# A change to a kernel

A Trainium2 kernel in raw Bass. Each change is traced through the code before it is run; then its result is given, and at the end why.

## The inputs

From the reference program:

~~~python
D_MODEL = 1024
BATCH = 1
SEQ = 512
DEPTH = 2
CHUNK = 64
Q_BLOCK = 128
RMS_EPS = 1e-6
ROPE_THETA = 500000.0
MLA_ROPE_THETA = 10000.0
MACARON_WEIGHT = 0.5
N_MOD = 9
D_FF = 2816
FOX_HEADS = 8
FOX_HD = 64
FOX_GATE_BIAS = 3.0
DSA_HEADS = 8
DSA_HD = 64
DSA_ROT = DSA_HD // 4
IDX_HEADS = 4
IDX_HD = 64
IDX_ROT = IDX_HD // 4
DSA_TOPK_MAX = 256
MLA_HEADS = 8
MLA_NOPE = 128
MLA_ROPE = 64
MLA_V = 128
MLA_Q_LORA = 384
MLA_KV_LORA = 256
MLA_DOWN = MLA_Q_LORA + MLA_KV_LORA + MLA_ROPE
HYB_SIZES = (FOX_HEADS * FOX_HD, FOX_HEADS * FOX_HD, FOX_HEADS * FOX_HD, FOX_HEADS,
             DSA_HEADS * DSA_HD, DSA_HEADS * DSA_HD, DSA_HEADS * DSA_HD,
             IDX_HEADS * IDX_HD, IDX_HEADS, IDX_HD)
HYB_IN = sum(HYB_SIZES)
HYB_OUT = FOX_HEADS * FOX_HD + DSA_HEADS * DSA_HD
N_EVEN = (DEPTH + 1) // 2
N_ODD = DEPTH // 2
D_FF_2 = 4 * D_MODEL
EPS = 1e-6
NEG_BIG = -1e30
M_HEADS = 4
M_DIM = D_MODEL // 16
M_WIDTH = M_HEADS * M_DIM
M_CONV = 4
M_CHUNK = 128
def setup_inputs(seed=0):
    out = dict(first_inputs(seed))
    for name, value in second_inputs(seed + 1).items():
        if name != "x":
            out[name + "_2"] = value
    return out
def setup_inputs(seed=0):
    import zlib
    import numpy as np
    out = dict(_drawn_inputs(seed))
    spreads = {}
    factors = {'norm_g': 5.083,
     'fox_b_f': 3.504,
     'mla_q_norm': 8.0,
     'mla_kv_norm': 8.0,
     'mlstm_norm_g_2': 8.0,
     'diff_q_norm_g_2': 7.515,
     'diff_k_norm_g_2': 7.57,
     'diff_subln_g_2': 4.37,
     'hgrn_lb_param_2': 3.283,
     'hgrn_norm_g_2': 8.0}
    for name, (base, spread) in spreads.items():
        noise = np.random.default_rng([zlib.crc32(name.encode()), seed]).standard_normal(out[name].shape)
        drawn = base * np.exp(spread * noise) if base else spread * noise
        out[name] = __import__('jax').numpy.asarray(drawn.astype(out[name].dtype))
    for name, factor in factors.items():
        out[name] = (out[name] * factor).astype(out[name].dtype)
    return out
~~~

## The kernel

This version passes the check below. Parts that the changes do not touch are left out, as marked.

~~~python
import math
from contextlib import ExitStack
import numpy as np
import concourse.bass as bass
from concourse import mybir
F32 = mybir.dt.float32
F32R = mybir.dt.float32r
I32 = mybir.dt.int32
U32 = mybir.dt.uint32
ALU = mybir.AluOpType
ACT = mybir.ActivationFunctionType
AX = mybir.AxisListType
P = 128
T = 512
NB = T // P
# ... lines 16 to 33 left out
DIFF_H = 4
# ... lines 35 to 52 left out
COFF2, NCONST2 = _offsets(CONSTS2)
# ... lines 54 to 65 left out
        for ch, per in chains:
# ... lines 67 to 77 left out
class Chain:
    def __init__(self, eng, sem):
        self.eng, self.sem, self.n = eng, sem, 0
        self.it, self.per, self.base = None, 0, 0
    def enter(self, per):
        self.base, self.per = self.n, per
# ... lines 84 to 87 left out
    def __call__(self, ins):
        self.n += 1
        ins.then_inc(self.sem, 1)
        self.eng.wait_ge(self.sem, self.n if self.it is None else self.it * self.per + self.n)
# ... lines 92 to 95 left out
        self.cut = 0
# ... lines 97 to 100 left out
        self.wo = False
        self.seen = {}
    def got(self, name, n=1):
        self.seen[name] = self.seen.get(name, 0) + n
        self.eng.wait_ge(self.sems(name), self.seen[name])
# ... lines 106 to 129 left out
XQ, XK, XO, AQ, AK, HQ, HF, HG, GI, GF, XV, AV, HV, SP = 0, 2, 4, 6, 10, 14, 16, 18, 20, 21, 22, 24, 28, 30
def build(nc, x, small, consts, consts2, pos, adab, w, out):
    with ExitStack() as ctx:
        sems = {}
        def s(name):
            if name not in sems:
                sems[name] = ctx.enter_context(nc.semaphore(name))
            return sems[name]
        place = {}
# ... lines 139 to 147 left out
        big = sb("big", [P, 32, T])
        wk = sb("wk", [P, 6, T])
        tabs = sb("tabs", [P, 4, T])
        ring = sb("ring", [P, RING, SLAB])
        S = sb("S", [P, 2, T])
        E = sb("E", [P, 4, T])
        ET = sb("ET", [P, 2, T])
        ada_in = sb("ada_in", [P, 2, DC * 256])
# ... lines 156 to 172 left out
        row_of = sb("row_of", [P, 8], F32R)
        u_lo = over("u_lo", [P, DC, T], "u")
        Z = nc.alloc_sbuf_tensor_at("Z", [P, 4, T], F32, offset=place["rt"])
# ... lines 176 to 181 left out
        big_r = over("big_r", [P, 32, T], "big")
# ... lines 183 to 185 left out
        cst2 = ada_in[:, :, :].rearrange("p a b -> p (a b)")
        gate_raw = cst2[:, NCONST2:NCONST2 + 64 * DEPTH].rearrange("p (l f c j) -> p l f c j", l=DEPTH, f=2, j=4)
        gate_flat = cst2[:, NCONST2:NCONST2 + 64 * DEPTH].rearrange("p (l i) -> p l i", l=DEPTH)
        gate_w = nc.alloc_sbuf_tensor_at("gate_w", [P, DEPTH, GATE_W], F32R, offset=place["ada_in"] + 4 * (NCONST2 + P))
        def gate_weights(l, c):
            return gate_w[:, l, 4 * c:4 * c + P]
        LP = [ctx.enter_context(nc.psum_tensor(f"LP{i}", [P, 2, T], F32)) for i in range(2)]
        XBS = ctx.enter_context(nc.psum_tensor("XB", [P, 4, T], F32))
# ... lines 194 to 201 stand in the diff
            return selw[:, 21 - i:21 - i + rows]
        def halves_of(i):
            return sel40[0:40, i * P:(i + 1) * P]
        def qk_rows(i, r=slice(0, 40)):
            return big[r, 26 + i, :]
        def qk_parts(i, r=slice(0, 40)):
# ... lines 208 to 214 stand in the diff
        def memory_step(n):
            return n % 2, n // 2
        def gate_row(i):
            return big[0:4, (GI, GF)[i], :] if i < 2 else tmp[0:4, (i - 2) // 2, T * (i % 2):T * (i % 2) + T]
        def gate_rest(i):
            return big[32 * i:32 * i + 4, 27 + i, :]
        RQ, RKV = tabs[:, 0, :], tabs[:, 1, :]
        def latent_root(i, b=0, n=NB):
            return st[:, 16 + 4 * i + b:16 + 4 * i + b + n]
        def latent_high(c):
            return big_r[:, KN + c, :] if c < CKV else kv_high[:, c - CKV, :]
        def latent_squares(c):
            return Z[:, c, :] if c < 4 else tmpf[:, 1024:1536]
        AD = tmp[:, :, :].rearrange("p a (b t) -> p (a b) t", t=T)
        OD = [tabs[:, 0:3, :].rearrange("p a b -> p (a b)").rearrange("p (j t) -> p j t", j=2),
              wk[:, 0:3, :].rearrange("p a b -> p (a b)").rearrange("p (j t) -> p j t", j=2)]
        def cc(name, a=0, n=None):
            t, (o, wd) = (cst, COFF[name]) if name in COFF else (cst2, COFF2[name])
            return t[:, o + a:o + (wd if n is None else a + n)]
        rt4 = st[:, 54:58]
        R = tabs[:, 3, :]
# ... lines 236 to 265 left out
        def blk(b):
            return slice(b * P, (b + 1) * P)
        def half(i):
            return slice(64 * (i % 2), 64 * (i % 2) + 64)
# ... lines 270 to 275 left out
        def ffn_order(up, down, ada, more=0):
# ... lines 277 to 292 left out
        for name, n, width, _, two in ORDER:
# ... lines 294 to 337 left out
        def first_ada(eng, a):
            if a < FIRST:
                eng.wait_ge(s(f"ada_first{a}"), 16)
            else:
                eng.wait_ge(s(f"ada_in{a % 2}"), 16)
# ... lines 343 to 345 left out
        def _(sp):
            pl = Place(sp, s)
            def load_ada(a, it):
# ... lines 349 to 354 left out
                sp.dma_start(ada_in[:, a % 2, :], src).then_inc(s(f"ada_in{a % 2}"), 16)
# ... lines 356 to 378 left out
            for name, n, width, _, _ in ORDER:
                n_ada = beside(pl, name)
                if name == consts2_at:
                    sp.wait_ge(s("ada_summed"), N_ADA)
                    sp.dma_start(cst2[:, 0:NCONST2], consts2).then_inc(s("const2_in"), 16)
# ... lines 384 to 408 left out
        def _(pe):
            pl = Place(pe, s)
            def mm(o, lhsT, rhs, start=True, stop=True):
                return pe.matmul(o, lhsT=lhsT, rhs=rhs, start=start, stop=stop)
# ... lines 413 to 496 left out
            def fill_heads(n, times):
                if times and pl.head + n // NB > 1:
                    pe.wait_ge(s("o_taken"), pl.head + n // NB - 1)
# ... lines 500 to 576 left out
            def diff_attention(l, score, val, beside):
                n_units = DIFF_H * NB
                u0, p0, h0 = 2 * l * n_units, pl.prob, pl.head
                for n in range(n_units + 3):
# ... lines 581 to 597 left out
                    if n >= 3:
                        i = n - 3
                        hh, qb = divmod(i, NB)
                        if qb == 0 and h0 + hh >= 2:
                            pe.wait_ge(s("o_taken"), h0 + hh - 1)
# ... lines 603 to 632 left out
            def index_products(first):
# ... lines 634 to 636 left out
                for n in range(first, first + 2):
# ... lines 638 to 640 left out
                    mm(idx_bank(n), big[half(i), IQ + i // 2, blk(qb)],
                       big[half(i), IK, 0:(qb + 1) * P]).then_inc(s("idx_done"), 1)
# ... lines 643 to 677 left out
            def duo_attention(pairs, scores, val, beside=None, wide=False):
                n_steps = pairs * NB
                for n in range(n_steps + 3):
# ... lines 681 to 696 left out
                    if n >= 3:
                        k, (g, qb) = pl.duo + n - 3, divmod(n - 3, NB)
                        if qb == 0 and wide:
                            pe.wait_ge(s("o_taken"), pl.head + 2 * g)
                        elif qb == 0 and pl.head + g >= 2:
                            pe.wait_ge(s("o_taken"), pl.head + g - 1)
# ... lines 703 to 728 left out
            pe.wait_ge(s("o_taken"), pl.head)
# ... lines 730 to 787 left out
            pe.wait_ge(s("o_taken"), pl.head)
# ... lines 789 to 792 left out
            for l in range(DEPTH):
# ... lines 794 to 899 left out
                def memory_scores(n):
                    cp, b = memory_step(n)
                    if n >= 2:
                        pe.wait_ge(s("ms_ready"), u0 + n - 1)
                    for j in range(2):
                        last = mm(LP[(n + 1) % 2][:, j, 0:T - b * P], big[half(j), XK + cp, blk(b)],
                                  big[half(j), XQ + cp, b * P:T])
                    last.then_inc(s("mqk_done"), 1)
# ... lines 908 to 911 left out
                def beside_maps(n):
# ... lines 913 to 925 left out
                    if n == 16:
                        pe.wait_ge(s("em_taken"), l + 1)
                        pl.got("conv_silu", 4)
                        memory_scores(0)
# ... lines 930 to 933 left out
                diff_attention(l, diff_score, lambda hh, b: av[:, b, blk(hh)], beside_maps)
                def weighted(n):
                    cp, b = memory_step(n)
                    pe.wait_ge(s("ms_ready"), u0 + n + 1)
                    sn = (S, ET)[n % 2]
                    for j in range(2):
                        hh = 2 * cp + j
                        mm(XB[cp][half(j), b * P:T], xv[:, b, 64 * hh:64 * hh + 64], sn[:, j, 0:T - b * P],
                           start=b == 0, stop=b == NB - 1)
                    for j in range(2):
                        rows = slice(32 * (2 * cp + j), 32 * (2 * cp + j) + 32)
                        last = mm(XB[2][rows, b * P:T], cc("ones", 0, 32), sn[:, j, 0:T - b * P],
                                  start=b == 0, stop=b == NB - 1)
# ... lines 947 to 986 stand in the diff
                    slot, p = slab % RING, group % 2
                    high, rest = w_high(pl.cut + k, DC * 256), w_lo[:, slot, :]
                    if chunks[0] == 2:
                        pe.wait_ge(s(f"lin_taken{p}"), group // 2)
                        if BESIDE[pl.cut + k]:
                            pe.wait_ge(s("wo_cut"), wo_cuts(pl.cut + k))
                        else:
                            pe.wait_ge(s("w_cut"), normal_cuts(pl.cut + k))
                    for c in chunks:
                        u_high, u_rest = src(c)
                        for f in range(2):
                            o, cols = LP[p][:, f, :], slice(c * 256 + f * P, c * 256 + f * P + P)
                            mm(o, high[:, cols], u_high, start=c == 2, stop=False)
                            mm(o, rest[:, cols], u_high, start=False, stop=False)
# ... lines 1001 to 1007 stand in the diff
                last.then_inc(s("den_cols"), 1)
                out_products(0, range(5, DC))
                pl.got("num_squared")
                for b in range(NB):
                    for cp in range(2):
# ... lines 1013 to 1018 stand in the diff
                    for b in range(NB):
                        for j in range(2):
                            last = mm(XB[2 + cp][half(j), blk(b)], mem_col(cp, j, b).to_broadcast([P, 64]), cc("ident"))
                last.then_inc(s("num_spread"), 1)
                out_products(1, range(6, DC))
                out_products(0, range(2))
                out_products(1, range(2))
                for k in (2, 3):
                    out_products(k, (2, 3, 4, 5, 6, 7, 0, 1))
                pl.cut += WIDTH[f"wo{l}"][0]
                pl.slab += WIDTH[f"wo{l}"][0]
                pl.group += WIDTH[f"wo{l}"][0]
                pl.wo = True
# ... lines 1032 to 1036 left out
        def _(act):
            pl = Place(act, s)
            def f(o, i, fn, **kw):
                return act.activation(o, i, fn, **kw)
            def high(q, it=0):
# ... lines 1042 to 1046 left out
                f(used_part(q, w_high(q, width)), used_part(q, ring[:, slot, 0:width]), ACT.Copy).then_inc(s("w_high"), 1)
            def high_quarter(q, i):
# ... lines 1049 to 1051 left out
                f(quarter(w_high(q, width), i), quarter(ring[:, slot, :], i), ACT.Copy).then_inc(s("wo_high"), 1)
            def high_mixed(name, c, n=1):
                o = mixed_high(name, c)
                if n == 1:
                    f(o, u[:, c, :], ACT.Copy).then_inc(s("mix_high"), 1)
                else:
                    f(big_r[:, AV + c:AV + c + n, :], u[:, c:c + n, :], ACT.Copy).then_inc(s("mix_high"), n)
# ... lines 1059 to 1078 left out
            def high_input(dst, shift=None):
                for c in range(DC):
                    act.wait_ge(s("u_scaled"), pl.tu + c + 1)
                    if shift is None:
                        f(dst[:, c, :], u[:, c, :], ACT.Copy).then_inc(s("u_high"), 1)
# ... lines 1084 to 1087 left out
            def late_chunk(c, gains, twice):
                f(u_hi2[:, c, :], h[:, c, :], ACT.Copy, scale=gains[:, c:c + 1]).then_inc(s("u_high"), 1)
                if c >= 3:
                    act.wait_ge(s("sq_added"), pl.seen.get("sq_added", 0) + c - 2)
                f(square_home(c, True), h[:, c, :], ACT.Square).then_inc(s("h_squared"), 1)
                if twice:
                    if c >= 3:
                        act.wait_ge(s("second_added"), c - 2)
                    f(square_home(c, True, True), h[:, c, :], ACT.Square, scale=sp_("final_g", c)).then_inc(s("seconds"), 1)
# ... lines 1097 to 1104 left out
            def late_rms(gains, per=1, cut_at=(7,), twice=False):
# ... lines 1106 to 1118 left out
                f(rt4, XB[1][:, 0:NB], ACT.Sqrt, scale=1.0 / D, bias=cc("eps")).then_inc(s("rt_ready"), 1)
                pl.norm += 1
                if twice:
                    pl.got("second_mean")
                    f(mean4, mean4, ACT.Sqrt, bias=cc("eps")).then_inc(s("second_root"), 1)
            def hrms(per=1, cut_at=(7,)):
# ... lines 1125 to 1143 left out
                f(rt4, XB[1][:, 0:NB], ACT.Sqrt, scale=1.0 / D, bias=cc("eps")).then_inc(s("rt_ready"), 1)
# ... lines 1145 to 1166 left out
            def angles(k):
                for i in range(4) if k == DC - 1 else ():
                    pl.got("ang_ready")
                    f(tabs[:, i, :], big[:, ANGLES[i], :], ACT.Sin).then_inc(s("tab_ready"), 1)
            def diff_attention(l, beside):
                n_units = DIFF_H * NB
                u0, p0 = 2 * l * n_units, pl.prob
                for n in range(n_units + 2):
# ... lines 1175 to 1183 left out
                    if n >= 2:
# ... lines 1185 to 1188 left out
                        f(ET[:, i % 2, 0:W], XB[3][:, 0:W], ACT.Copy).then_inc(s("pt_done"), 1)
                    beside(n)
                pl.prob += n_units
            def duo_attention(pairs, beside=None, behind=None):
                n_steps = pairs * NB
                for n in range(n_steps + 2):
                    if n >= 2:
# ... lines 1196 to 1200 left out
                        f(pt[:, :, 0:W], LP[1][:, :, 0:W], ACT.Copy).then_inc(s("duo_pt"), 1)
# ... lines 1202 to 1222 left out
            def index_relus(first):
                for n in range(first, first + 2):
                    act.wait_ge(s("idx_done"), n + 1)
                    f(idx_bank(n), idx_bank(n), ACT.Relu, scale=0.125).then_inc(s("idx_relu"), 1)
            def hyb_take(k):
                g, c = pl.group + k, 2 * HYB_ORDER[k]
                act.wait_ge(s("lin_done"), pl.slab + k + 1)
                if c == IK:
# ... lines 1231 to 1236 left out
                    f(big[64:128, IK, :], o[0:64, :], ACT.Copy).then_inc(s(f"lin_taken{g % 2}"), 1)
# ... lines 1238 to 1240 left out
            def gates_and_index(k, it):
# ... lines 1242 to 1246 left out
                if k == 2:
                    pl.got("gate_abs")
                    f(hyb_row(2), hyb_row(2), ACT.Exp, scale=-1.0).then_inc(s("scalar_chain"), 1)
                    pl.got("scalar_chain")
                    f(gate_logs, hyb_row(2), ACT.Ln, bias=1.0).then_inc(s("gate_ln"), 1)
            def take_gates(first, banks):
                for i, bank in enumerate(banks):
                    act.wait_ge(s("cum_spread"), first + i + 1)
                    f(cum_tile(first + i), bank[:, :], ACT.Copy).then_inc(s("cum_taken"), 1)
# ... lines 1256 to 1280 left out
            def latent_square(k, it):
# ... lines 1282 to 1286 left out
                f(o, LP[(first + k) % 2][:, 0:n, :], ACT.Square).then_inc(s("latent_squared"), 1)
            def round_latents(k):
                act.wait_ge(s(f"lin_taken{(first + k) % 2}"), (first + k) // 2 + 1)
                for c in ((0, 1), (2, 3), (4,))[k]:
                    f(latent_high(c), big[:, c, :], ACT.Copy).then_inc(s("latent_high"), 1)
# ... lines 1292 to 1314 left out
            for l in range(DEPTH):
# ... lines 1316 to 1320 left out
                def squares_of(k, it):
                    k += 1
                    if 1 <= k < 5:
                        act.wait_ge(s("lin_done"), pl.slab + k)
                        c = 22 + 2 * ((k - 1) % 2)
                        f(big[:, c:c + 2, :], LP[(first + k) % 2][:, :, :], ACT.Square).then_inc(s("qk_squared"), 1)
                        c = AQ + 2 * k - 2
                        gains = sp_("qn", l) if k < 3 else key_gain(l)
                        f(big[:, c:c + 2, :], LP[(first + k) % 2][:, :, :], ACT.Copy, scale=gains)\
                            .then_inc(s(f"lin_taken{(first + k) % 2}"), 1)
                    if k == 1:
                        f(gate_rest(0), XB[2][64:68, :], ACT.Copy)
                        f(gate_rest(1), XB[2][96:100, :], ACT.Copy).then_inc(s("gates_moved"), 1)
# ... lines 1334 to 1346 left out
                def behind_slab(k):
                    if k == 2:
                        qk_root(0)
                    if k == 4:
                        pl.got("gate_abs")
                        f(gate_row(4), gate_row(4), ACT.Exp, scale=-1.0).then_inc(s("scalar_chain"), 1)
                        pl.got("scalar_chain")
                        f(gate_row(4), gate_row(4), ACT.Ln, bias=1.0).then_inc(s("gate_ln"), 1)
                        qk_root(1)
                    if k == 5:
                        slab_taken(k)
                        f(big[:, SP:SP + 2, :], big[:, HF:HF + 2, :], ACT.Sigmoid, scale=-1.0).then_inc(s("scalar_chain"), 1)
# ... lines 1359 to 1367 left out
                    if k == 7:
                        pl.got("em_log")
                        f(gate_row(0), gate_row(0), ACT.Exp, scale=-1.0).then_inc(s("em_rows"), 1)
# ... lines 1371 to 1386 left out
                def square_head(g, home):
                    act.wait_ge(s("o_taken"), o0 + g + 1)
                    f(home, u[:, 2 + g, :], ACT.Square).then_inc(s("mix_squared"), 1)
                def memory_exp(n):
# ... lines 1391 to 1394 left out
                    for j in range(2):
                        hh = 2 * cp + j
                        f(E[:, 2 * (n % 2) + j, 0:T - b * P], Z[:, hh, b * P:T], ACT.Exp,
                          bias=tokw[:, 4 * b + hh:4 * b + hh + 1]).then_inc(s("me_done"), 1)
                def beside_maps(n):
                    if n == 9:
                        pl.got("h_mix")
                        f(tabs[:, 0:2, :], u[:, 6:8, :], ACT.Square).then_inc(s("mix_squared"), 1)
                        square_head(0, wk[:, 0, :])
                    if n in (10, 12):
                        pl.got("g_ready")
                        f(Z[:, n - 10:n - 8, :], LP[1][:, :, :], ACT.Copy).then_inc(s("g_taken"), 1)
                    if n == 13:
                        square_head(1, wk[:, 1, :])
                    if n == 16:
                        square_head(2, wk[:, 2, :])
                        act.wait_ge(s("probs_done"), pl.prob + DIFF_H * NB - 1)
                        memory_exp(0)
                diff_attention(l, beside_maps)
                act.wait_ge(s("probs_done"), pl.prob)
                memory_exp(1)
                square_head(3, tabs[:, 2, :])
                high_quarter(pl.cut, 0)
# ... lines 1418 to 1438 stand in the diff
                high(pl.cut + 3)
                pl.got("mix_ready")
                high_mixed(f"wo{l}", 0, 2)
                pl.slab += WIDTH[f"wo{l}"][0]
                pl.group += WIDTH[f"wo{l}"][0]
                pl.cut += WIDTH[f"wo{l}"][0]
                late_rms(sp_("norm2", l * DC, DC), 2, (4, 6))
                for part in "ab":
                    g0 = pl.group
                    pl.low += 8
                    def square(k, it):
                        p = (g0 + k) % 2
                        act.wait_ge(s(f"lin_taken{p}"), at((g0 + k) // 2 + 1, it, RING // 2))
                        f(tmp[:, p, :], tmp[:, p, :], ACT.Square).then_inc(s("silu_done"), 1)
                    layer(f"up{l}{part}", square)
                    layer(f"down{l}{part}", last=part == "b")
        @block.gpsimd
        def _(gp):
            pl = Place(gp, s)
            def rest(q, it=0):
                slab, width = CUT_SLABS[q]
                gp.wait_ge(s("w_high"), at(normal_cuts(q), it, RING))
                gp.tensor_tensor(used_part(q, w_lo[:, slab % RING, 0:width]), used_part(q, ring[:, slab % RING, 0:width]),
                                 used_part(q, w_high(q, width)).bitcast(F32), ALU.subtract).then_inc(s("w_cut"), 1)
# ... lines 1463 to 1561 left out
            def rope(k, it):
# ... lines 1563 to 1565 left out
                for c in HYB_TURN[k] if k < len(HYB_TURN) else ():
# ... lines 1567 to 1569 left out
                    gp.tensor_tensor(big[:, 22 + r % 2, :], big[:, c, :], tabs[:, 1, :], ALU.mult).then_inc(s("rope_cos"), 1)
# ... lines 1571 to 1626 left out
        def _(dve):
            pl = Place(dve, s)
            link = Chain(dve, s("vector_chain"))
            tt, ts, stt = dve.tensor_tensor, dve.tensor_scalar, dve.scalar_tensor_tensor
            def ada_acc_(a, it, amid=None, slot=0):
# ... lines 1632 to 1634 left out
                else:
                    dve.wait_ge(s(f"ada_in{a % 2}"), at(16 * (a // 2 - FIRST // 2 + 1), it, 16 * RING // 2))
# ... lines 1637 to 1665 left out
            def take(name, body, before=None):
                n = WIDTH[name][0]
                n_ada = beside(pl, name)
                def one(k, it):
# ... lines 1670 to 1688 left out
            def root_total():
                dve.wait_ge(s("rt_ready"), pl.norm + 1)
                pl.norm += 1
                dve.reciprocal(root4(0, NB), rt4).then_inc(s("rstd_ready"), 1)
            def quarter_rest(q, i):
                slab, width = CUT_SLABS[q]
                pl.got("wo_high")
                ins = tt(quarter(w_lo[:, slab % RING, :], i), quarter(ring[:, slab % RING, :], i),
                         quarter(w_high(q, width), i).bitcast(F32), ALU.subtract)
                if i == 3:
                    ins.then_inc(s("wo_cut"), 1)
            def rest_mixed(name, c):
                pl.got("mix_high")
                tt(u_lo[:, c, :], u[:, c, :], mixed_high(name, c).bitcast(F32), ALU.subtract).then_inc(s("mix_cut"), 1)
# ... lines 1703 to 1734 left out
            def late_input(gains, twice=False):
# ... lines 1736 to 1743 left out
                if twice:
                    link(dve.reciprocal(first4, rt4))
                    link(tt(mean4, first4, first4, ALU.mult))
                    stt(mean4, XB[1][:, NB:2 * NB], 1.0 / D, mean4, ALU.mult, ALU.mult).then_inc(s("second_mean"), 1)
# ... lines 1748 to 1750 left out
                else:
                    dve.reciprocal(root4(0, NB), rt4).then_inc(s("rstd_ready"), 1)
# ... lines 1753 to 1768 left out
            def cut_hidden(k, it, p, first, per, product):
# ... lines 1770 to 1774 left out
                ts(big_r[:, dyn(big, k, it, per, per), :], o, 1.0, None, ALU.mult).then_inc(s("h_high"), 1)
# ... lines 1776 to 1779 left out
            def position_table(i):
# ... lines 1781 to 1789 left out
                for freq, quarter in ((("invf16", 0), ("invf16", 1), ("invf64", 0), ("invf64", 1))[i],):
# ... lines 1791 to 1794 left out
                    link(ts(x2, x2, MAGIC, None, ALU.subtract))
                    link(stt(x1, x2, -C1, x1, ALU.mult, ALU.add))
                    link(stt(x1, x2, -C2, x1, ALU.mult, ALU.add))
                    link(stt(x1, x2, -C3, x1, ALU.mult, ALU.add))
                    link(ts(x1, x1, math.pi / 2 * quarter, -3.1415925, ALU.add, ALU.max))
                    ts(o, x1, 3.1415925, None, ALU.min).then_inc(s("ang_ready"), 1)
                    dve.wait_ge(s("ang_ready"), i + 1)
            def second_block_constants():
                dve.wait_ge(s("const2_in"), 16 * (1 + 2 * DEPTH))
# ... lines 1804 to 1809 stand in the diff
                link(ts(seld, cc("blk64", 0, 46), 0.0, None, ALU.mult))
                for r in (0, 32):
                    link(dve.tensor_copy(seld[:, 6 + r:8 + r], selw[:, 6:8]))
                link(ts(sel40[0:40, :], cc("causal")[0:40, :], 0.0, None, ALU.mult))
                for r in (0, 32):
                    link(dve.tensor_copy(sel40[r:r + 8, :].rearrange("p (i t) -> p i t", t=64),
                                         cc("ident", r, 8)[r:r + 8, :].unsqueeze(2).to_broadcast([8, 8, 64])))
                link(ts(gate_w[:, :, 0:64], gate_flat, 1.0, None, ALU.mult))
                link(tt(gate_w[:, :, 64:128], gate_flat, gate_w[:, :, 0:64].bitcast(F32), ALU.subtract))
# ... lines 1819 to 1824 left out
                for l in range(DEPTH):
                    ins = tt(st[:, 18 + 2 * l:20 + 2 * l], lb[:, 2 * l:2 * l + 2], st[:, 16:18], ALU.subtract)
# ... lines 1827 to 1829 left out
                link(dve.reciprocal(st[:, 28:30], st[:, 26:28]))
# ... lines 1831 to 1848 left out
            def ffn(l, j, up, down):
# ... lines 1850 to 1856 left out
                def add(k, it, p):
                    at_ = dyn(h, k, it, 1, 1)
                    o, g = h[:, at_, :], gate[:, at_]
                    stt(o, LP[p][:, 0:1, :], g, o, ALU.mult, ALU.add).then_inc(s(f"lin_taken{p}"), 1)
# ... lines 1861 to 1904 left out
            def diff_attention(l, dst, lam, beside):
                n_units = DIFF_H * NB
                u0, p0, h0 = 2 * l * n_units, pl.prob, pl.head
                def out_of(g):
                    dve.wait_ge(s("pv_done"), p0 + (g + 1) * NB)
                    dve.tensor_copy(u[:, dst + g, :], LP[0][:, (h0 + g) % 2, :]).then_inc(s("o_taken"), 1)
# ... lines 1911 to 1937 left out
            def duo_attention(pairs, bias, dst, beside=None, wide=False):
                n_steps = pairs * NB
                def out_of(g):
                    dve.wait_ge(s("pv_duo"), pl.duo + (g + 1) * NB)
                    for j in range(2) if wide else ():
                        dve.tensor_copy(u[:, dst + 2 * g + j, :], LP[0][:, j, :]).then_inc(s("o_taken"), 1)
                    if not wide:
                        dve.tensor_copy(u[:, dst + g, :], LP[0][:, (pl.head + g) % 2, :]).then_inc(s("o_taken"), 1)
                for n in range(n_steps + 3):
# ... lines 1947 to 1958 left out
                    if 1 <= n <= n_steps:
# ... lines 1960 to 1962 left out
                        link(dve.reciprocal(stat[:, e:e + 2, 3:4], stat[:, e:e + 2, 1:2]))
                        for j in range(2):
                            ts(E[:, e + j, 0:W], E[:, e + j, 0:W], stat[:, e + j, 3:4], None, ALU.mult)\
# ... lines 1966 to 1971 left out
                pl.head += 2 * pairs if wide else pairs
# ... lines 1973 to 1978 left out
            dve.wait_ge(s("bias_in"), 16)
            dve.wait_ge(s("ada_summed"), UP0)
            tt(mod[:, 0:2 * UP0], XB[3][:, 0:2 * UP0], modb[:, 0:2 * UP0], ALU.add).then_inc(s("ada_done"), UP0)
            ffn(0, 0, "gu00", "dn00")
            dve.wait_ge(s("const_in"), 32)
            pl.got("tab_ready", 4)
            link(dve.tensor_reduce(turn_sign, cc("rot16"), AX.X, ALU.add))
            link(ts(tabs[:, 0, :], tabs[:, 0, :], turn_sign, -1.0, ALU.mult, ALU.mult))
            for r in (0, 32):
                link(dve.tensor_copy(row_of[r:r + 32, :], cc("ident", r, 8)[r:r + 32, :]))
            mod_in(0, 1)
            def gates_high():
                r40, g = slice(0, 40), pl.group + 1
                dve.wait_ge(s(f"lin_taken{g % 2}"), g // 2 + 1)
                link(ts(hyb_row(0), big[r40, GT, :], sp_("foxb")[r40, :], None, ALU.add))
                link(ts(hyb_row(1), hyb_row(0), 0.0, None, ALU.min))
                stt(hyb_row(2), hyb_row(0), -1.0, hyb_row(0), ALU.mult, ALU.max).then_inc(s("gate_abs"), 1)
            def gates_sum():
                pl.got("gate_ln")
                link(tt(gate_logs, hyb_row(1), gate_logs, ALU.subtract))
                link(dve.tensor_tensor_scan(hyb_row(1), ones_row(slice(0, 40)), gate_logs, 0.0, ALU.mult, ALU.add))
                low = slice(32, 40)
                link(ts(cum_parts[0:40, :], hyb_row(1), 1.0, None, ALU.mult))
                tt(cum_parts[low, :], sq[low, 1, :], cum_parts[low, :].bitcast(F32), ALU.subtract)\
                    .then_inc(s("cum_ready"), 1)
            def index_sums(first):
                for n in range(first, first + 2):
# ... lines 2006 to 2010 left out
                    stt(sc, idx_bank(n), iwc, before, ALU.mult, ALU.add).then_inc(s("idx_used"), 1)
# ... lines 2012 to 2097 left out
            def latent_recip(i):
                pl.got("latent_root")
                dve.reciprocal(latent_root(i), latent_root(i)).then_inc(s("latent_recip"), 1)
# ... lines 2101 to 2104 left out
            def scaled(dst0, tile):
                def body(k, it, p):
                    tt(big[:, dst0 + 2 * k:dst0 + 2 * k + 2, :], LP[p][:, :, :],
                       tile.unsqueeze(1).to_broadcast([P, 2, T]), ALU.mult).then_inc(s(f"lin_taken{p}"), 1)
# ... lines 2109 to 2125 left out
            def values_taken(k, it, p):
                tt(mv[k], LPF[p].rearrange("p (t c) -> p t c", c=256),
                   latent_root(1).unsqueeze(2).to_broadcast([P, NB, 256]), ALU.mult).then_inc(s(f"lin_taken{p}"), 1)
# ... lines 2129 to 2144 left out
            for l in range(DEPTH):
# ... lines 2146 to 2156 left out
                def gates_begin():
                    link(ts(gate_row(3), gate_row(1), sp_("gateb", 2 * l + 1)[r4, :], None, ALU.add))
                    link(ts(gate_row(2), gate_row(3), 0.0, None, ALU.min))
                    stt(gate_row(4), gate_row(3), -1.0, gate_row(3), ALU.mult, ALU.max).then_inc(s("gate_abs"), 1)
# ... lines 2161 to 2171 left out
                def turn_qk(k):
                    g = pl.group - 1 + k
                    dve.wait_ge(s(f"lin_taken{g % 2}"), g // 2 + 1)
                    for i in range(2):
# ... lines 2176 to 2180 left out
                        tt(big[:, c, :], sines, Z[:, r % 2, :], ALU.add).then_inc(s("rope_done"), 1)
# ... lines 2182 to 2216 left out
                def exponents(step):
# ... lines 2218 to 2222 left out
                    tt(X[:, :, 1, :], Bv[:, :, 1, :], ref, ALU.subtract).then_inc(s("x_ready"), 1)
# ... lines 2224 to 2318 left out
                def gate_diagonal(n):
# ... lines 2320 to 2323 left out
                    tt(g, g, cc("tri").unsqueeze(1).to_broadcast([P, 2, P]), ALU.add).then_inc(s("g_diag"), 1)
                def memory_weights(n):
# ... lines 2326 to 2328 left out
                    if n >= 2:
                        dve.wait_ge(s("m_out"), u0 + n - 1)
                    stt((S, ET)[n % 2][:, :, 0:W], LP[(n + 1) % 2][:, :, 0:W], 0.125, E[:, 2 * (n % 2):2 * (n % 2) + 2, 0:W],
# ... lines 2332 to 2341 left out
                        memory_weights(0)
                diff_attention(l, 2, st[:, 50 + l:51 + l], beside_maps)
                link(ts(st[:, 52:53], sp_("subln", l), 1.0 - init, None, ALU.mult))
                pl.got("h_g")
                pl.got("o_sigmoid")
# ... lines 2347 to 2374 stand in the diff
                link(tt(mem_cols, mem_cols, den, ALU.max))
                link(stt(mem_cols, mem_cols, RMS_EPS, mem_cols, ALU.mult, ALU.mult))
                pl.got("num_summed")
                stt(mem_cols, XB[3][:, 0:16], 1.0 / P, mem_cols, ALU.mult, ALU.add).then_inc(s("num_rows"), 1)
                pl.got("num_squared")
                link(stt(u[:, 0:2, :], XBS[:, 0:2, :], sp_("mnorm", l), big[:, XO:XO + 2, :], ALU.mult, ALU.mult))
                pl.got("num_root")
                dve.reciprocal(mem_cols, mem_cols).then_inc(s("num_recip"), 1)
                pl.got("num_spread")
                tt(u[:, 0:2, :], u[:, 0:2, :], XBS[:, 2:4, :], ALU.mult).then_inc(s("mix_ready"), 1)
                pl.got("mix_high", 2)
                tt(u_lo[:, 0:2, :], u[:, 0:2, :], big_r[:, AV:AV + 2, :].bitcast(F32), ALU.subtract)\
# ... lines 2387 to 2390 left out
                take(f"wo{l}", add2, lambda k: squares_before(k, True))
                pl.wo = True
                late_input(sp_("norm2", l * DC, DC))
                def square(k, it, p):
# ... lines 2395 to 2397 left out
                    stt(o, LP[p][:, :, :], 0.0, over_two(R), ALU.max, ALU.mult).then_inc(s(f"lin_taken{p}"), 1)
                    dve.wait_ge(s("silu_done"), at(pl.silu + k + 1, it, RING))
                    ts(big_r[:, dyn(big, k, it, 2, 2), :], o, 1.0, None, ALU.mult).then_inc(s("h_high"), 1)
# ... lines 2401 to 2409 left out
def _const_table(lam):
# ... lines 2411 to 2421 left out
    for name, half in (("rot16", 8), ("rot64", 32)):
# ... lines 2423 to 2438 left out
        same = i[:, None] // (2 * b) == i[None, :] // (2 * b)
        lv.append((same & (i[:, None] // b % 2 == 0) & (i[None, :] // b % 2 == 1)) * 1.0)
    put("levels", np.concatenate(lv, 1))
    for name, rot, theta in (("invf16", 16, 500000.0), ("invf64", 64, 10000.0)):
        half = rot // 2
        f = np.exp(np.float32(-math.log(theta) * 2.0) * np.arange(half, dtype=np.float32) / np.float32(rot))
        col = np.zeros((64, 1), np.float32)
# ... lines 2446 to 2449 left out
    half = 8
# ... lines 2451 to 2459 left out
    for cp in range(2):
        for half in range(2):
# ... lines 2462 to 2477 left out
    def put(name, v, at=0, rows=P):
# ... lines 2479 to 2527 left out
        for i, part in enumerate("ab"):
# ... lines 2529 to 2549 left out
    got = r.results[0]["out"]
    return np.ascontiguousarray(got.transpose(1, 0, 2).reshape(D, T).T)[None]
~~~

## The check

Each version is built for the chip and then run in the instruction-level simulator with its race detector on. The run must end, and the outputs must be finite and agree with the reference within bounds. A version can fail by a data race, a semaphore race, a deadlock, NaN or inf, wrong values, a read of memory that it has not written, or a refusal by the build. The simulator fills memory that was never written with NaN and refuses most reads of bytes that still belong to an earlier tile. The race detector takes semaphore waits and drains, with what follows from them, as order. Queue order serves between TensorE's matmuls and transposes, except in the row-tile case below; on another engine it does not order a compute instruction's write after an earlier compute instruction's read, whatever the distance. It also counts as data races, when nothing orders them, two engines on one PSUM bank and 32-partition quadrant, reads included; two matmuls from different row tiles of one tiling mode into one bank and quadrant; and two Pool instructions in which different Q7 cores both read or both write the same 16 partitions, the cores being counted from each operand's start partition. A wait on an engine's compute instruction covers its earlier compute instructions. Most reads of SBUF or PSUM bytes last written under another tensor's name are refused, padding included.

## Change 1, to the kernel above

~~~diff
--- before.py
+++ after.py
@@ -194,8 +194,14 @@
         XB = [XBS[:, i, :] for i in range(4)]
         LPF = [t[:, :, :].rearrange("p a b -> p (a b)") for t in LP]
         sel40 = nc.alloc_sbuf_tensor_at("sel40", [P, T], F32R, offset=place["ada_in"] + 4 * (NCONST2 + T))
+        ones_at = nc.alloc_sbuf_tensor_at("ones_at", [P, P], F32R, offset=place["ada_in"] + 4 * (NCONST2 + 2 * T + 120))
         selw = cst2[:, NCONST2 + 2 * T:NCONST2 + 2 * T + 32]
         seld = cst2[:, NCONST2 + 2 * T + 32:NCONST2 + 2 * T + 78]
+        selh = cst2[:, NCONST2 + 2 * T + 78:NCONST2 + 2 * T + 114]
+        def strip(b):
+            return slice(32 * b, 32 * b + 32)
+        def head_sums(i):
+            return selh[:, 3 - i:35 - i] if i < DIFF_H else half_sums(i - 2, 32)
         def half_sums(i, rows):
             return seld[:, 6 - 2 * i:6 - 2 * i + rows]
         def full_sums(i, rows):
@@ -208,7 +214,11 @@
             return big_r[r, 29 - i, :]
         def mix_col(i, b=None, n=1):
             return ada_acc[:, 0:32] if b is None else ada_acc[:, 8 * b + i:8 * b + i + n]
+        mix_roots, mix_whole = big[:, GI, 0:P], big[:, GI, P:2 * P]
+        mix_parts = big_r[:, GF, 0:P], big_r[:, GF, P:2 * P]
         em_cols, mem_cols = ada_acc[:, 32:48], ada_acc[:, 48:64]
+        def mix_bank(i):
+            return LP[0][:, 0, :] if i == 5 else XB[3][:, :]
         def mem_col(cp, j, b):
             o = 4 * b + 2 * cp + j
             return mem_cols[:, o:o + 1]
@@ -947,40 +957,41 @@
                     last.then_inc(s("m_out"), 1)
                 def mix_sum(i, square):
                     for b in range(NB):
-                        o = 8 * b + i
-                        if i < DIFF_H:
-                            last = mm(XB[3][:, o:o + 1], square[:, blk(b)], cc("ones", 0, 1))
-                        else:
-                            last = mm(XB[3][:, o:o + 2], square[:, blk(b)], selw[:, 6:8])
+                        last = mm(XB[3][strip(b), 0:P], head_sums(i), square[:, blk(b)], start=i == 4, stop=i == 3)
                     return last
                 def mix_spread(i):
                     if i == 0:
                         pl.got("mix_recip")
-                    else:
+                    elif i < 5:
                         pe.wait_ge(s("mix_scaled"), 6 * l + i)
-                    for b in range(NB):
-                        if i < DIFF_H:
-                            last = mm(XB[3][:, blk(b)], mix_col(i, b).to_broadcast([P, P]), cc("ident"))
-                        for j in range(2) if i >= DIFF_H else ():
-                            last = mm(XB[3][half(j), blk(b)], mix_col(2 * i - 4 + j, b).to_broadcast([P, 64]), cc("ident"))
+                    for b in range(NB) if i < DIFF_H else ():
+                        for part in mix_parts:
+                            r = 32 * b + i
+                            last = mm(mix_bank(i)[:, blk(b)], ones_at[:, r:r + 1].to_broadcast([P, P]), part,
+                                      start=part is mix_parts[0], stop=part is mix_parts[1])
+                    for b in range(NB) if i >= DIFF_H else ():
+                        for j in range(2):
+                            r = 32 * b + 2 * i - 4 + j
+                            last = mm(mix_bank(i)[half(j), blk(b)], cc("ident", r, 1).to_broadcast([P, 64]), mix_whole)
                     last.then_inc(s("mix_spread"), 1)
+                weighted(0)
+                pe.wait_ge(s("o_taken"), pl.head)
+                memory_scores(1)
                 pl.got("mix_squared", 4)
                 for cp in range(2):
-                    mix_sum(4 + 2 * cp, tabs[:, cp, :])
+                    mix_sum(4 + cp, tabs[:, cp, :])
                 for hh in range(3):
                     mix_sum(hh, wk[:, hh, :])
-                pe.wait_ge(s("o_taken"), pl.head)
-                memory_scores(1)
-                weighted(0)
+                memory_scores(2)
+                weighted(1)
                 pl.got("mix_squared")
                 mix_sum(3, tabs[:, 2, :]).then_inc(s("mix_summed"), 1)
-                for n in range(2, 2 * NB + 1):
+                for n in range(3, 2 * NB + 1):
                     if n < 2 * NB:
                         memory_scores(n)
                     weighted(n - 1)
-                    if n >= 4:
-                        mix_spread(n - 4)
-                mix_spread(5)
+                    if n >= 5:
+                        mix_spread(n - 5)
                 src = mixed(f"wo{l}")
                 def out_products(k, chunks):
                     slab, group = pl.slab + k, pl.group + k
@@ -1001,7 +1012,10 @@
                             last = mm(o, high[:, cols], u_rest, start=False, stop=c == 1)
                     if chunks[-1] == 1:
                         last.then_inc(s("lin_done"), 1)
-                out_products(0, range(2, 5))
+                out_products(0, range(2, 4))
+                mix_spread(4)
+                mix_spread(5)
+                out_products(0, range(4, 5))
                 pl.got("den_copied")
                 for b in range(NB):
                     last = pe.transpose(XB[2][:, blk(b)], E[:, 0, blk(b)], cc("ident"))
@@ -1013,6 +1027,7 @@
                         o = 4 * b + 2 * cp
                         last = mm(XB[3][:, o:o + 2], Z[:, cp, blk(b)], selw[:, 6:8])
                 last.then_inc(s("num_summed"), 1)
+                pe.wait_ge(s("mix_scaled"), 6 * (l + 1))
                 out_products(1, range(2, 6))
                 pl.got("num_recip")
                 for cp in range(2):
@@ -1418,21 +1433,22 @@
                 for n in range(2, 2 * NB):
                     memory_exp(n)
                     high_quarter(pl.cut + (n - 1) // 4, (n - 1) % 4)
-                    if n == 2:
+                    if n == 3:
                         pl.got("mix_summed")
-                        f(mix_col(0), XB[3][:, 0:32], ACT.Sqrt, scale=1.0 / P, bias=cc("eps")).then_inc(s("mix_root"), 1)
-                    if n >= 5:
-                        act.wait_ge(s("mix_scaled"), 6 * l + n - 4)
-                        high_mixed(f"wo{l}", n - 3)
+                        f(mix_roots, XB[3][:, 0:P], ACT.Sqrt, scale=1.0 / P, bias=cc("eps")).then_inc(s("mix_root"), 1)
+                    if n >= 6:
+                        act.wait_ge(s("mix_scaled"), 6 * l + n - 5)
+                        high_mixed(f"wo{l}", n - 4)
                 high_quarter(pl.cut + 1, 3)
-                act.wait_ge(s("mix_scaled"), 6 * l + 4)
-                high_mixed(f"wo{l}", 5)
+                for c in (4, 5):
+                    act.wait_ge(s("mix_scaled"), 6 * l + c - 1)
+                    high_mixed(f"wo{l}", c)
+                act.wait_ge(s("m_out"), (l + 1) * 2 * NB)
+                f(E[:, 0, :], XB[2][:, :], ACT.Copy).then_inc(s("den_copied"), 1)
+                f(Z[:, 0:2, :], XBS[:, 0:2, :], ACT.Square).then_inc(s("num_squared"), 1)
                 for i in (4, 5):
                     pl.got("h_gated")
                     high_mixed(f"wo{l}", 2 + i)
-                act.wait_ge(s("m_out"), (l + 1) * 2 * NB)
-                f(E[:, 0, :], XB[2][:, :], ACT.Copy).then_inc(s("den_copied"), 1)
-                f(Z[:, 0:2, :], XBS[:, 0:2, :], ACT.Square).then_inc(s("num_squared"), 1)
                 high(pl.cut + 2)
                 pl.got("num_rows")
                 f(mem_cols, mem_cols, ACT.Sqrt).then_inc(s("num_root"), 1)
@@ -1804,6 +1820,9 @@
                 tt(gain[:, :], sp_("final_g", 0, DC), sp_("norm1", 0, DC), ALU.mult).then_inc(s("gain_ready"), 1)
                 link(ts(cc("causal"), cc("causal"), -1.0, None, ALU.mult))
                 link(ts(selw, cc("blk64", 0, 32), 0.0, None, ALU.mult))
+                link(ts(selh, cc("blk64", 0, 36), 0.0, None, ALU.mult))
+                link(dve.tensor_copy(selh[:, 3:4], cc("ones", 0, 1)))
+                link(dve.tensor_copy(ones_at[:, :], cc("ident")))
                 link(ts(selw[:, 6:7], cc("blk64", 0, 1), 2.0, None, ALU.mult))
                 link(ts(selw[:, 7:8], cc("blk64", 64, 1), 2.0, None, ALU.mult))
                 link(dve.tensor_copy(selw[:, 21:22], cc("ones", 0, 1)))
@@ -2347,28 +2366,37 @@
                 def mix_scale(i):
                     pl.got("mix_spread")
                     gains = st[:, 52:53] if i < DIFF_H else sp_("hnorm", l)
-                    stt(u[:, 2 + i, :], u[:, 2 + i, :], gains, XB[3][:, :], ALU.mult, ALU.mult)\
+                    stt(u[:, 2 + i, :], u[:, 2 + i, :], gains, mix_bank(i), ALU.mult, ALU.mult)\
                         .then_inc(s("mix_scaled"), 1)
                     if i >= DIFF_H:
                         dve.wait_ge(s("mix_scaled"), 6 * l + i + 1)
                         cp = i - DIFF_H
                         tt(u[:, 6 + cp, :], u[:, 6 + cp, :], big[:, HG + cp, :], ALU.mult).then_inc(s("h_gated"), 1)
+                def mix_factors():
+                    pl.got("mix_root")
+                    link(dve.reciprocal(mix_whole, mix_roots))
+                    link(ts(mix_parts[0], mix_whole, 1.0, None, ALU.mult))
+                    tt(mix_parts[1], mix_whole, mix_parts[0].bitcast(F32), ALU.subtract).then_inc(s("mix_recip"), 1)
                 for n in range(1, 2 * NB + 1):
                     if n < 2 * NB - 1:
                         gate_diagonal(n + 1)
                     if n < 2 * NB:
                         memory_weights(n)
-                    quarter_rest(pl.cut + (n - 1) // 4, (n - 1) % 4)
-                    if n == 3:
-                        pl.got("mix_root")
-                        dve.reciprocal(mix_col(0), mix_col(0)).then_inc(s("mix_recip"), 1)
-                    if n >= 4:
-                        mix_scale(n - 4)
-                    if n >= 6:
-                        rest_mixed(f"wo{l}", n - 4)
-                mix_scale(5)
+                    if n <= 4:
+                        quarter_rest(pl.cut, n - 1)
+                    if n == 4:
+                        mix_factors()
+                    if n >= 5:
+                        mix_scale(n - 5)
+                    if n >= 7:
+                        rest_mixed(f"wo{l}", n - 5)
+                rest_mixed(f"wo{l}", 4)
+                for i in (4, 5):
+                    mix_scale(i)
                 for c in (5, 6, 7):
                     rest_mixed(f"wo{l}", c)
+                for i in range(4):
+                    quarter_rest(pl.cut + 1, i)
                 dve.wait_ge(s("den_cols"), l + 1)
                 den = XB[2][:, 0:T:32]
                 link(stt(mem_cols, den, -1.0, em_cols, ALU.mult, ALU.max))
~~~

### Trace

1. Diff in order.
- Allocations: `ones_at` (128 F32R columns at NCONST2+1144), `selh` (columns NCONST2+1102 to 1138), and helpers `strip`, `head_sums`.
- `mix_roots`, `mix_whole` and `mix_parts` sit in big slots 20 and 21; `mix_bank(5)` is LP[0] half 0.
- PE: `mix_sum` gives 32-row strips of XB[3]; `mix_spread` is rewritten; `weighted(0)` moves before the `o_taken` wait; the loop is shifted; spreads 4 and 5 sit among the out products; a `mix_scaled` wait is added before `out_products(1)`.
- ACT: root of [P,128] at n==3; `high_mixed` is shifted; the `den_copied` and `num_squared` work moves before `h_gated`.
- Constants: writes of `selh` and `ones_at`.
- DVE: `mix_factors`, shifted `mix_scale`/`rest_mixed`, and `quarter_rest(pl.cut + 1)` moved to the end.

2. Do the new constants overlap or lack a writer? `seld` ends at 2T+78, `selh` spans 78 to 114, `ones_at` 120 to 248. They are disjoint. ada_in has 2*1024*2 = 4096 columns; NCONST2 is left out, so the total cannot be formed. `selh` gets zeros, then column 3 gets ones. `ones_at` is written under its own name from ident and linked. PE reads it under that name, as F32R against F32R `mix_parts`, which DVE writes through `big_r`. Legal and initialised.

3. Are the selectors right? `selh[:, 3-i:35-i]` has its one in relative column i; for i=0 it ends at 35, within 36. For i=4, `half_sums(2, 32)` is seld[:, 2:34], whose columns 6 and 7 become rows 4 and 5. For i=5 it is seld[:, 0:32], rows 6 and 7. The duplicate at 38 and 39 stays outside. The value 2 with scale 1/128 gives 1/64, the old factor.

4. Accumulation in strips: the order is 4, 5, 0, 1, 2, then 3 after `memory_scores(2)` (LP[1]) and `weighted(1)` (XB[0], XB[2]). Start is on i==4 only, once for each b, and strip b is quadrant b. The Trainium skill's PSUM page says `first_mm` clears the bank over the written quadrants only, so the four groups do not disturb each other. All 128 rows are written, unused ones as 0, so sqrt(eps) and its reciprocal stay finite.

5. Does the spread pick the right row? With stationary column r of ident broadcast, out[m,t] = part[r,t]. For b=2, i=1, r=65 is head 1 of block 2. For i=5, j=1, r = 32b+7. The two parts accumulate back to back, start then stop. The high/residual split keeps the precision. Values match the old ones.

6. Can `weighted(0)` run before `o_taken`? It writes XB[0] and XB[2], not LP[0]. PE has already run the last PV step, which follows the last transposes and probabilities, so the score readers are behind it. `memory_scores(1)`, which writes LP[0], still follows the wait. XB[3]'s last ACT copy precedes that PV step too.

7. Are slots 20 and 21 free? They held `gate_row(0)` and `gate_row(1)` in partitions 0 to 3. The ACT write follows `mix_summed`, a PE increment after waits on `ms_ready`, so earlier PE and DVE reads are covered. Live data includes XV 22-23, HG 18-19 and `mixed_high` from AV for chunks 0 and 1. The home of the other mixed chunks is left out, as are any other users of 20 and 21. Nothing printed collides.

8. Main loop, for a cycle. PE: w0, s1, sums, s2, w1, sum3; n=3: s3,w2; n=4: s4,w3; n=5: s5,w4,spread0; n=8: w7,spread3. ACT at n=3 runs exp(3) before waiting on `mix_summed`, which needs only weights(1) and `square_head(3)`. DVE at n=4 runs weights(4), the fourth quarter rest (ACT's is at its n=4) and `mix_factors`. At n=5, `mix_scale(0)` needs w4, hence weights(4). ACT n=6 waits for `mix_scaled` 6l+1 only after exp(6). DVE n=7 `rest_mixed(2)` needs that copy. No cycle.

9. Tail. PE `out_products(0, 2..3)` needs `wo_cut` of the first slab (DVE n=4) and cuts 2, 3 (n=7, 8). Spread4 waits 6l+4, given by `mix_scale(3)` at n=8. Spread5 needs nothing new. DVE `rest_mixed(4)` needs ACT's copy at 6l+3. ACT's `m_out` wait is met by w7. DVE then does scales 4 and 5, rests 5 to 7, second-slab quarters and only then `den_cols`; PE's `out_products(1)` wants the second `wo_cut` after that point. All are reachable.

10. Does spread5 in LP[0] destroy an open `out_products(0)` group in LP[p]? That holds only if p = 0. Widths are left out, so the parity is estimated. The second input projection has 10 feature slabs (XQ, XK, XO, AQ 2, AK 2, HQ, HF, HG) and 4 value slabs, 14, even. Wo is 4 and the FFN passes are even, so both layers share one parity. Before that come 14 hybrid slabs, 4 output, 3 for 704 latent columns, 6 for 1536, 8 for 2048, 4 output, and even FFN counts. The sum is odd, so p=1. This fits the added wait before `out_products(1)`, whose bank is LP[0]. Scores(7) in LP[0] are read before `ms_ready` lets w7 go. The suspicion closes on an estimate.

11. Is XB[3] overwritten by the numerator sums while `mix_scale(4)` reads it? The new explicit wait comes only after those sums. But `out_products(0, range(5, DC))` precedes them and uses u_lo chunks 5 to 7, cut by `rest_mixed(5)` onward, after both scales on DVE. The waits inside `mixed` are left out, yet chunk operands depend on them. A wait on `mix_cut` covers the scales.

12. Moved ACT writes to E[:,0] and Z[:,0:2]: `m_out` at 8(l+1) implies `ms_ready` for weights(7), which waited on every `me_done`. Earlier ACT reads of Z and DVE reads of E are ordered. XB[2] is rewritten by PE only after `den_copied`.

13. Counts: `mix_squared` is 4+1; `mix_high` runs c=2..7 then 0,1, in the same order as the rests; `wo_high` is eight in slab order; `mix_spread` and `mix_scaled` are six a layer. In `mix_factors` each dependent step is linked.

14. No certain fault is found. The riskiest access is spread5 in LP[0] between parts of `out_products(0)`, closed by the odd group parity, and its reuse by `out_products(1)`, closed by `pe.wait_ge(s("mix_scaled"), 6 * (l + 1))`. The forecast is a pass, with doubt over unseen slots and space.

Verdict before the run: it passes the check (chance of passing: 77 in 100).

### Result

The version passed the check. It also gave the right result on a Trainium2 chip.

## Why change 1 passed

A near version failed with a data race:

~~~text
PsumBankConflict: PSUM bank conflict (core 0): PE WRITE(XB) and the earlier PE WRITE(XB) both use PSUM bank 7, partitions 0-31, and nothing orders them: the earlier instruction is PE instruction #10147 and engine PE is only synchronized with PE instructions through #10136. PSUM collision: two Tensor Engine matmuls from different row tiles (stationary operands at SBUF partitions 0 and 32, tiling mode 32x128) write the same PSUM bank quadrant (partitions 0-127 and 0-127) without ordering. The PE array runs different row tiles of one tiling mode concurrently; on trn2 this is NRT error 1004 (PSUM_COLLISION) at 4 or more fp32 columns per matmul and silently wrong sums at 1-2 columns.
[cut]
~~~

From that version to this one (the hunks that bear on the fault; one other is left out):

~~~diff
--- before.py
+++ after.py
@@ -195,5 +195,5 @@
         LPF = [t[:, :, :].rearrange("p a b -> p (a b)") for t in LP]
         sel40 = nc.alloc_sbuf_tensor_at("sel40", [P, T], F32R, offset=place["ada_in"] + 4 * (NCONST2 + T))
-        pair_of = nc.alloc_sbuf_tensor_at("pair_of", [P, 2, P], F32R, offset=place["ada_in"] + 4 * (NCONST2 + 2 * T + 120))
+        ones_at = nc.alloc_sbuf_tensor_at("ones_at", [P, P], F32R, offset=place["ada_in"] + 4 * (NCONST2 + 2 * T + 120))
         selw = cst2[:, NCONST2 + 2 * T:NCONST2 + 2 * T + 32]
         seld = cst2[:, NCONST2 + 2 * T + 32:NCONST2 + 2 * T + 78]
@@ -965,12 +965,13 @@
                     elif i < 5:
                         pe.wait_ge(s("mix_scaled"), 6 * l + i)
-                    for part in mix_parts:
-                        for b in range(NB):
-                            if i < DIFF_H:
-                                one = row_of[strip(b), i:i + 1].to_broadcast([32, P])
-                            else:
-                                one = pair_of[strip(b), i - DIFF_H, :]
-                            last = mm(mix_bank(i)[:, blk(b)], one, part[strip(b), :], start=part is mix_parts[0],
-                                      stop=part is mix_parts[1])
+                    for b in range(NB) if i < DIFF_H else ():
+                        for part in mix_parts:
+                            r = 32 * b + i
+                            last = mm(mix_bank(i)[:, blk(b)], ones_at[:, r:r + 1].to_broadcast([P, P]), part,
+                                      start=part is mix_parts[0], stop=part is mix_parts[1])
+                    for b in range(NB) if i >= DIFF_H else ():
+                        for j in range(2):
+                            r = 32 * b + 2 * i - 4 + j
+                            last = mm(mix_bank(i)[half(j), blk(b)], cc("ident", r, 1).to_broadcast([P, 64]), mix_whole)
                     last.then_inc(s("mix_spread"), 1)
                 weighted(0)
@@ -1822,8 +1823,5 @@
                 link(ts(selh, cc("blk64", 0, 36), 0.0, None, ALU.mult))
                 link(dve.tensor_copy(selh[:, 3:4], cc("ones", 0, 1)))
-                for i in range(2):
-                    for j in range(2):
-                        col = row_of[:, 4 + 2 * i + j:5 + 2 * i + j].bitcast(F32)
-                        link(dve.tensor_copy(pair_of[:, i, 64 * j:64 * j + 64], col.to_broadcast([P, 64])))
+                link(dve.tensor_copy(ones_at[:, :], cc("ident")))
                 link(ts(selw[:, 6:7], cc("blk64", 0, 1), 2.0, None, ALU.mult))
                 link(ts(selw[:, 7:8], cc("blk64", 64, 1), 2.0, None, ALU.mult))
~~~

The easiest place to break is the spread of the root factors into XB[3]. The factors of block b sit in rows 32b onward. The passing code still contracts over all 128 partitions and picks the row with a column: `ones_at[:, r:r + 1].to_broadcast([P, P]), part`, and for the last two `cc("ident", r, 1).to_broadcast([P, 64]), mix_whole`. Every stationary operand starts at partition 0, so all four blocks use one row tile, and queue order serves. The two `half(j)` outputs are different column tiles in different quadrants.

The near version sliced the contraction instead: `row_of[strip(b), i:i + 1].to_broadcast([32, P])` against `part[strip(b), :]`. Its message names stationary operands at partitions 0 and 32, mode 32x128, and PSUM bank 7. In the printed spread, those start partitions belong to the b=0 and b=1 matmuls into XB[3]. The deciding rule stands in the message and on the Trainium skill's PSUM page: different row tiles of one tiling mode may not write one bank and quadrant unordered, even in disjoint columns.

The loop order matters too. The near version ran `part` outside `b`, each first part with start set. By the PSUM page each start clears the whole bank's bits, so the residuals of blocks 0 to 2 would overwrite the high parts (not run). Here `for part in mix_parts` is inside `b`, so each pair completes before the next start.

The trace in hindsight. The forecast was right. Steps 4 and 5 carried most of it: strip sums with one start per quadrant, and spread pairs "back to back". No step asked whether the spreads stay in one row tile, the risk that the near version met; step 5 traced the full-column operand without using it for that. Step 4 is false in "`weighted(1)` (XB[0], XB[2])": `memory_step(1)` is (1, 0), so it writes XB[1] and XB[2]; XB[3] stays untouched, so the finding stands. Step 10 rested on estimated slab counts, steps 11 and 12 on waits left out, steps 2 and 7 on unseen space and slot users. The pass shows that no race, refusal or wrong value arose from those doubts; it does not print the group parity.

To carry over. When matmuls into one PSUM bank select rows of their operands, check whether they slice the contraction partitions at different starts, which in one tiling mode creates row tiles that queue order does not separate in one bank and quadrant, or keep all 128 and select by column. Check also that each start/stop pair closes before another start in that bank and quadrant.
